# A change to a kernel

A Trainium2 kernel in Tile. Each change is traced through the code before it is run; then its result is given, and at the end why.

## The inputs

From the reference program:

~~~python
D_MODEL = 1024
BATCH = 1
SEQ = 512
DEPTH = 2
N_A = DEPTH // 2
N_B = DEPTH - N_A
HG_HEADS = 8
HG_EXPAND = 128
HG_FDIM = HG_HEADS * HG_EXPAND
HG_HEAD_V = D_MODEL // HG_HEADS
HG_CHUNK = 64
DA_HEADS = 8
DA_HEAD_DIM = D_MODEL // (2 * DA_HEADS)
DA_V_DIM = 2 * DA_HEAD_DIM
DA_QDIM = DA_HEADS * 2 * DA_HEAD_DIM
DA_VDIM_TOTAL = DA_HEADS * DA_V_DIM
Q_BLOCK = 128
REL_BUCKETS = 32
REL_MAX_DIST = 128
D_FF = 2816
CONV_W = 3
EPS = 1e-6
kernel_name = 'yoco_hgrn2_diffattn_convffn'
_drawn_inputs = setup_inputs
def setup_inputs(seed: int = 0) -> dict:
    key = jax.random.key(seed)
    ks = jax.random.split(key, 22)
    def nrm(k, shape, scale):
        return jax.random.normal(k, shape, jnp.float32) * scale
    def gain(k, shape):
        return 1.0 + nrm(k, shape, 0.02)
    D = D_MODEL
    return {
        'x': nrm(ks[0], (BATCH, SEQ, D), 1.0),
        'a_w_in': nrm(ks[1], (N_A, D, 3 * HG_FDIM + HG_HEADS * HG_HEAD_V), D ** -0.5),
        'a_w_out': nrm(ks[2], (N_A, HG_HEADS * HG_HEAD_V, D), (HG_HEADS * HG_HEAD_V) ** -0.5),
        'a_gnorm': gain(ks[3], (N_A, HG_HEADS * HG_HEAD_V)),
        'a_lb_logits': nrm(ks[4], (N_A + 1, HG_FDIM), 0.5),
        'b_w_q': nrm(ks[5], (N_B, D, DA_QDIM), D ** -0.5),
        'b_w_o': nrm(ks[6], (N_B, DA_VDIM_TOTAL, D), DA_VDIM_TOTAL ** -0.5),
        'b_lam_q1': nrm(ks[7], (N_B, DA_HEAD_DIM), 0.1),
        'b_lam_k1': nrm(ks[8], (N_B, DA_HEAD_DIM), 0.1),
        'b_lam_q2': nrm(ks[9], (N_B, DA_HEAD_DIM), 0.1),
        'b_lam_k2': nrm(ks[10], (N_B, DA_HEAD_DIM), 0.1),
        'b_subln': gain(ks[11], (N_B, DA_V_DIM)),
        'kv_norm': gain(ks[12], (D,)),
        'kv_w': nrm(ks[13], (D, DA_QDIM + DA_VDIM_TOTAL), D ** -0.5),
        'rel_table': nrm(ks[14], (REL_BUCKETS, DA_HEADS), 0.5),
        'norm_mix': gain(ks[15], (DEPTH, D)),
        'norm_ffn': gain(ks[16], (DEPTH, D)),
        'ffn_w_up': nrm(ks[17], (DEPTH, D, 2 * D_FF), D ** -0.5),
        'ffn_conv_w': nrm(ks[18], (DEPTH, CONV_W, 2 * D_FF), CONV_W ** -0.5),
        'ffn_conv_b': nrm(ks[19], (DEPTH, 2 * D_FF), 0.02),
        'ffn_w_down': nrm(ks[20], (DEPTH, D_FF, D), D_FF ** -0.5),
        'final_norm': gain(ks[21], (D,)),
    }
def setup_inputs(seed=0):
    import zlib
    import numpy as np
    out = dict(_drawn_inputs(seed))
    spreads = {}
    factors = {'a_gnorm': 4.178,
     'b_lam_k1': 24.272,
     'b_lam_q2': 21.912,
     'b_lam_k2': 33.955,
     'b_subln': 24.53,
     'kv_norm': 4.083,
     'norm_ffn': 2.907,
     'final_norm': 7.537,
     'b_lam_q1': 8.0,
     'ffn_conv_b': 2.777}
    for name, (base, spread) in spreads.items():
        noise = np.random.default_rng([zlib.crc32(name.encode()), seed]).standard_normal(out[name].shape)
        drawn = base * np.exp(spread * noise) if base else spread * noise
        out[name] = __import__('jax').numpy.asarray(drawn.astype(out[name].dtype))
    for name, factor in factors.items():
        out[name] = (out[name] * factor).astype(out[name].dtype)
    return out
~~~

## The kernel

This version passes the check below. Parts that the changes do not touch are left out, as marked.

~~~python
import math
from collections import deque
from contextlib import ExitStack
import numpy as np
import concourse.bass as bass
import concourse.tile as tile
from concourse import mybir
from concourse._compat import with_exitstack
F32 = mybir.dt.float32
F32R = mybir.dt.float32r
I32 = mybir.dt.int32
AF = mybir.ActivationFunctionType
ALU = mybir.AluOpType
AX = mybir.AxisListType
PSUM = bass.MemoryType.PSUM
P = 128
T = 512
D = 1024
KD = D // P
NH = 8
DFF = 2816
KF = DFF // P
EPS = 1e-6
KB, QB = 6, 3
ORDERED = {mybir.EngineType.PE, mybir.EngineType.DVE, mybir.EngineType.Activation, mybir.EngineType.Pool}
U0, U1, U2, U3 = 8, 2, 3, 1
class Trunk:
    def __init__(self, tc, a, o):
        self.tc, self.nc, self.a, self.o = tc, tc.nc, a, o
    def enter(self, ctx):
        tc = self.tc
        self.cp = ctx.enter_context(tc.tile_pool(name="const", bufs=1))
        self.wp = ctx.enter_context(tc.tile_pool(name="weights", bufs=3))
        self.xp = ctx.enter_context(tc.tile_pool(name="xsplit", bufs=2 * KD))
        self.sp = ctx.enter_context(tc.tile_pool(name="small", bufs=2))
        self.dp = ctx.enter_context(tc.tile_pool(name="scratch", bufs=1, space=bass.MemoryType.DRAM))
    def const(self, shape, name, src=None, dt=F32):
        t = self.cp.tile(shape, dt, tag=name, name=name)
        if src is not None:
            self.nc.sync.dma_start(t, src)
        return t
    def split(self, x, hi, lo, gain=None):
        nc = self.nc
        if gain is None:
            i = nc.scalar.copy(hi, x)
            j = nc.vector.tensor_tensor(lo, x, hi.bitcast(F32), ALU.subtract)
        else:
            i = nc.scalar.activation(hi, x, AF.Identity, scale=gain)
            j = nc.vector.scalar_tensor_tensor(lo, x, gain, hi.bitcast(F32), ALU.mult, ALU.subtract)
        self.last = (i.ins, j.ins)
    def x_split(self, n, g, pool=None):
        pool = pool or self.xp
        g = None if g is None else self.gain(g, n)
        hi = pool.tile([P, T], F32R, tag="xs", name=f"xh{n}", bufs=2 * KD)
        lo = pool.tile([P, T], F32R, tag="xs", name=f"xl{n}", bufs=2 * KD)
        self.split(self.x[n], hi, lo, g)
        return hi, lo
    def stage(self, src, width=1024, gain=None, k0=0, cols=P):
        st = self.wp.tile([P, 1024], F32, tag="wst", name="wst", bufs=3)
        self.nc.sync.dma_start(st[:, :width], src)
        if gain is not None:
            n = width // cols
            w = st[:, :width].rearrange("p (k c) -> p k c", k=n)
            g = self.gains[:, gain, k0:k0 + n].unsqueeze(2).broadcast_to([P, n, cols])
            self.nc.gpsimd.tensor_tensor(w, w, g, ALU.mult)
        return st
    def weight_tiles(self):
        return (self.wp.tile([P, 1024], F32R, tag="whi", name="whi"),
                self.wp.tile([P, 1024], F32R, tag="wlo", name="wlo"))
    def weight_split(self, st, width=1024):
        hi, lo = self.weight_tiles()
        self.split(st[:, :width], hi[:, :width], lo[:, :width])
        return hi, lo
    def weights(self, src, width=1024):
        return self.weight_split(self.stage(src, width), width)
    def mm3(self, out, s, m, start, stop):
        mm = self.nc.tensor.matmul
        mm(out, s[0], m[0], start=start, stop=False)
        mm(out, s[0], m[1], start=False, stop=False)
        mm(out, s[1], m[0], start=False, stop=stop)
    def banks(self, ctx, name, **tags):
        self.ps = ctx.enter_context(self.tc.tile_pool(name=f"ps_{name}", bufs=1, space=PSUM, reuse_waits="tile"))
        self.tags = tags
    def bank(self, tag="mm"):
        n, size = self.tags[tag]
        return self.ps.tile([P, size * T], F32, tag=tag, name=tag, bufs=n)
    def proj(self, ps, w, xs, ks, first=0, last=KD - 1):
        hi, lo = w[0], w[1]
        for k in ks:
            j = k - w[2] if len(w) > 2 else k
            c = slice(j * P, (j + 1) * P)
            self.mm3(ps, (hi[:, c], lo[:, c]), xs[k], k == first, k == last)
    def proj_first(self, items, xs, last, between=()):
        for n, (ps, w) in enumerate(items):
            self.proj(ps, w, xs, range(last))
            if n < len(between):
                between[n]()
        for ps, w in items:
            self.proj(ps, w, xs, [last])
    def norm_steps(self, acc, name, tag):
        got = []
        return (lambda: got.append(self.sums(acc, tag)),
                lambda: got.append(self.rstd(got[0], name, tag))), got
    def sq_add(self, acc, x, first):
        nc = self.nc
        if first:
            nc.scalar.activation(acc, x, AF.Square)
        else:
            sq = self.sp.tile([P, T], F32, tag="sq", name="sq", bufs=2)
            nc.scalar.activation(sq, x, AF.Square)
            nc.vector.tensor_tensor(acc, acc, sq, ALU.add)
    def rsqrt_steps(self, out, ms, n):
        v, sp = self.nc.vector, self.sp
        def tmp(dt=F32):
            return sp.tile([P, 4], dt, tag="rs", name="rs", bufs=18)[:, :n]
        i = tmp(I32)
        steps = [lambda: v.tensor_scalar(i, ms.bitcast(I32), -0.5, float(0x5F3759DF), ALU.mult, ALU.add)]
        def newton(r, rn):
            t, u = tmp(), tmp()
            return [lambda: v.scalar_tensor_tensor(t, r, -0.5, ms, ALU.mult, ALU.mult),
                    lambda: v.tensor_tensor(u, t, r, ALU.mult),
                    lambda: v.scalar_tensor_tensor(rn, u, 1.5, r, ALU.add, ALU.mult)]
# ... lines 123 to 128 left out
    def rsqrt(self, out, ms, n):
        for step in self.rsqrt_steps(out, ms, n):
            step()
    def sums(self, acc, tag, chunks=range(4)):
        ss = self.bank(tag)
        for c in chunks:
            self.nc.tensor.matmul(ss[:, c:c + 1], acc[:, c * P:(c + 1) * P], self.ones[:, 0:1], start=True, stop=True)
        return ss
    def rstd(self, ss, name, tag, n=D):
        nc, sp = self.nc, self.sp
        ms = sp.tile([P, 4], F32, tag="rms", name=f"rms_{name}")
        nc.vector.tensor_scalar(ms, ss[:, 0:4], 1.0 / n, EPS, ALU.mult, ALU.add)
        rc = sp.tile([P, 4], F32, tag="rcol", name=f"rcol_{name}")
        self.rsqrt(rc, ms, 4)
        dg = sp.tile([P, 4, P], F32, tag="rdiag", name=f"rdiag_{name}", bufs=1)
# ... lines 144 to 147 left out
        rb = sp.tile([P, T], F32, tag="rbc", name=f"rbc_{name}")
        nc.scalar.copy(rb, rb_ps)
        return rb, rc
    def setup(self):
        nc, a = self.nc, self.a
        nc.scalar.preload_act_table_set("sigmoid_and_others")
        self.gains = self.cp.tile([P, 7, KD], F32, tag="gains", name="gains")
        nc.scalar.dma_start(self.gains, a["gains"])
        self.x = [self.const([P, T], f"x{n}") for n in range(KD)]
        self.ones = self.const([P, P], "ones")
        nc.gpsimd.memset(self.ones, 1.0)
    def setup_rest(self):
        nc, a = self.nc, self.a
        pk = self.cp.tile([P, 497], F32, tag="pack", name="pack")
        nc.scalar.dma_start(pk, a["pack"])
        self.ident = pk[:, 0:128]
        self.lbl = pk[:, 128:144].rearrange("p (r h) -> p r h", r=2)
        self.cw = pk[:, 144:408].rearrange("p (l i n) -> p l i n", l=2, i=3)
        self.cb = pk[:, 408:496].rearrange("p (l n) -> p l n", l=2)
        self.subg = pk[:, 496:497]
        self.mask = self.cp.tile([P, 144], I32, tag="mask", name="mask")
        nc.scalar.dma_start(self.mask, a["c_mask"])
    def gain(self, which, n):
        return self.gains[:, which, n:n + 1]
    def hgrn(self, start, xs, acc, on_tile):
        tc, nc, a, sp = self.tc, self.nc, self.a, self.sp
        v, s = nc.vector, nc.scalar
        with ExitStack() as ctx:
            hp = ctx.enter_context(tc.tile_pool(name="hgrn", bufs=1))
# ... lines 177 to 187 left out
            dl = hp.tile([P, NH], F32, tag="dl", name="dl")
            v.tensor_tensor(dl, self.lbl[:, 0], self.lbl[:, 1], ALU.subtract)
            lb = hp.tile([P, NH], F32, tag="lb", name="lb")
            om = hp.tile([P, NH], F32, tag="om", name="om")
            s.activation(lb, dl, AF.Sigmoid)
            s.activation(om, dl, AF.Sigmoid, scale=-1.0)
            scd = [hp.tile([P, 4, P], F32, tag=f"scd{i}", name=f"scd{i}") for i in range(2)]
            sd = [hp.tile([P, 4, 32], F32, tag=f"sd{i}", name=f"sd{i}") for i in range(2)]
            for t in scd + sd:
                nc.gpsimd.memset(t, 0.0)
            oacc = hp.tile([P, T], F32, tag="oacc", name="oacc")
            ys = [(hp.tile([P, T], F32R, tag=f"yh{h}", name=f"yh{h}"),
                   hp.tile([P, T], F32R, tag=f"yl{h}", name=f"yl{h}")) for h in range(NH)]
            def big(tag, name, bufs):
                return hp.tile([P, T], F32, tag=tag, name=name, bufs=bufs)
            def project(n):
                w = self.weights(a["w_fqg"][n])
                ps = self.bank("mm")
                self.proj(ps, w, xs, range(KD))
                return ps
            def values(qt):
                ws = [self.weights(a["w_i"][qt, hf]) for hf in range(2)]
                vt = hp.tile([P, 4, 256], F32, tag="vt", name="vt", bufs=2)
# ... lines 211 to 220 left out
            def prep(h, f_ps, q_ps):
# ... lines 222 to 227 left out
                F = big("F", "F", 1)
# ... lines 229 to 235 left out
                r1 = hp.tile([P, 10, P], F32, tag="r1", name="r1", bufs=2)
# ... lines 237 to 244 left out
                suf = hp.tile([P, 2, P], F32, tag="suf", name="suf")
                tot = hp.tile([P, P], F32, tag="tot", name="tot")
# ... lines 247 to 250 left out
                kv_, k4v = by4(ks[1]), by4(k4)
                s.copy(k4v[:, 3], kv_[:, 3])
                v.tensor_tensor(k4v[:, 2], kv_[:, 2], F4[:, 3], ALU.mult)
                v.tensor_tensor(k4v[:, 0:2], kv_[:, 0:2], suf, ALU.mult)
                ks[4] = k4
                r2 = hp.tile([P, 7, 32, 4], F32, tag="r2", name="r2", bufs=1)
# ... lines 257 to 264 left out
                su2 = hp.tile([P, 2, 32], F32, tag="su2", name="su2")
                tot16 = hp.tile([P, 32], F32, tag="tot16", name="tot16")
# ... lines 267 to 270 left out
                k16 = big("K", "k16", KB)
                s.copy(by16(k16)[:, 3], by16(k4)[:, 3])
                v.tensor_tensor(by16(k16)[:, 2], by16(k4)[:, 2], bc4(t4[:, 3]), ALU.mult)
                v.tensor_tensor(by16(k16)[:, 0:2], by16(k4)[:, 0:2], bc4(su2), ALU.mult)
                ks[16] = k16
                qs = {16: big("Q", "q16", QB)}
                q16v = by16(qs[16])
                s.copy(q16v[:, 0], r2[:, 0])
                for i_, ty in ((1, 1), (2, 4), (3, 6)):
                    v.tensor_tensor(q16v[:, i_], r2[:, ty], bc4(t4[:, 0]), ALU.mult)
                b, tt = 16, tot16
                while b < 128:
# ... lines 283 to 286 left out
                    qn, kn = big("Q", f"q{2 * b}", QB), big("K", f"k{2 * b}", KB)
                    s.copy(half(qn)[:, 0], half(qs[b])[:, 0])
                    v.tensor_tensor(half(qn)[:, 1], half(qs[b])[:, 1], bcb(tv[:, 0]), ALU.mult)
                    s.copy(half(kn)[:, 1], half(ks[b])[:, 1])
                    v.tensor_tensor(half(kn)[:, 0], half(ks[b])[:, 0], bcb(tv[:, 1]), ALU.mult)
                    tn = hp.tile([P, n], F32, tag=f"tot{2 * b}", name=f"tot{2 * b}")
# ... lines 293 to 296 left out
            def intra(h, vt, r1, r2, qs, ks, tt):
                mm = nc.tensor.matmul
                pa = self.bank("at")
                for bk in range(16):
                    c, g = bk // 4, bk % 4
                    st = slice(32 * bk, 32 * bk + 32)
                    row = slice(32 * g, 32 * g + 32)
                    mm(pa[row, c * P:c * P + 80], ks[1][:, st], r1[:, :, 8 * bk:8 * bk + 8],
                       start=True, stop=True, tile_position=(0, 32 * g))
                    mm(pa[row, c * P + 80:c * P + 128], ks[4][:, st], r2[:, 1:7, 2 * bk:2 * bk + 2, :],
                       start=True, stop=True, tile_position=(0, 32 * g))
                pb = self.bank("at")
# ... lines 309 to 325 left out
                kt = hp.tile([P, 3 * P], F32, tag="kt", name="kt")
                s.copy(kt, pk[:, 0:3 * P])
                pv = self.bank("at")
                for c in range(3):
                    mm(ch(pv, c), ch(kt, c), vh(c), start=True, stop=True)
                S = hp.tile([P, 3, P], F32, tag="S", name="S")
                s.copy(S[:, 0], ch(pv, 0))
                for c in (1, 2):
                    v.scalar_tensor_tensor(S[:, c], S[:, c - 1], tt[:, c:c + 1], ch(pv, c), ALU.mult, ALU.add)
# ... lines 335 to 343 left out
                def put(dst, m, src):
                    m = m.unsqueeze(1).broadcast_to([P, 4] + list(m.shape)[1:])
                    v.copy_predicated(dst, m, src)
# ... lines 347 to 356 left out
                for g in range(4):
                    row = slice(32 * g, 32 * g + 32)
                    s.copy(sct[row, :, 32 * g:32 * g + 32], sdt[row])
                for g in range(2):
                    row = slice(64 * g, 64 * g + 32)
                    s.copy(sct[row, :, 64 * g + 32:64 * g + 64],
                           pb[row, 64:192].rearrange("p (c o) -> p c o", c=4))
                s.copy(sct[0:64, :, 64:128], pb[0:64, 192:448].rearrange("p (c o) -> p c o", c=4))
                po = self.bank("at")
                for j in range(4):
# ... lines 367 to 370 left out
            def gate(h, g_ps):
                ge, sg = big("tmp", "ge", 4), big("tmp", "sg", 4)
                v.tensor_tensor(ge, g_ps, rb, ALU.mult)
                s.activation(sg, ge, AF.Sigmoid)
                gg = big("gg", "gg", 2)
                v.tensor_tensor(gg, ge, sg, ALU.mult)
                return gg
            def keep(h, po):
                o = big("o", "o", 2)
                self.sq_add(oacc, po, h == 0)
                s.copy(o, po)
                return o
            def readout(h, o, gg):
                y = big("tmp", "y", 4)
                v.scalar_tensor_tensor(y, o, self.gain(6, h), gg, ALU.mult, ALU.mult)
                self.split(y, *ys[h])
# ... lines 387 to 402 left out
            readout(NH - 1, o[NH - 1], gg[1])
            steps, got = self.norm_steps(oacc, "o", "at")
            self.residual(a["w_ao"], ys, KD, on_tile, lambda: got[1][0], True, between=steps,
                          extra=[self.bank("at") for _ in range(2)])
    def residual(self, w_src, ys, kt, on_tile, rb=None, late=False, extra=(), between=(), final=None):
        v = self.nc.vector
        def finish(n, ps):
            if rb is not None:
                t = self.sp.tile([P, T], F32, tag="res", name="res", bufs=1)
                v.tensor_tensor(t, ps, rb(), ALU.mult)
                v.tensor_tensor(self.x[n], self.x[n], t, ALU.add)
            else:
                v.tensor_tensor(self.x[n], self.x[n], ps, ALU.add)
            on_tile(n)
        n0 = 0
        if late:
            n0 = 3
            banks = (list(extra) + [self.bank() for _ in range(n0)])[:n0]
            items = [(banks[n], self.weights(w_src[n])) for n in range(n0)]
            self.proj_first(items, ys, kt - 1, between)
            for n in range(n0):
                finish(n, items[n][0])
        for n in range(n0, KD):
            if final is not None and n == KD - 1:
                self.last_tile(w_src[n], ys, kt, *final)
                break
# ... lines 429 to 434 left out
    def last_tile(self, w_src, ys, kt, acc, out):
        nc, v, sp = self.nc, self.nc.vector, self.sp
        ws = []
        for k0 in range(0, kt, 8):
            wd = min(8, kt - k0)
            ws.append(self.weights(w_src[:, k0 * P:(k0 + wd) * P], wd * P))
        x = self.x[KD - 1]
        def product(ps, half, ks):
            t = slice(half * 256, half * 256 + 256)
            for k in ks:
                hi, lo = ws[k // 8]
                c = slice(k % 8 * P, k % 8 * P + P)
                self.mm3(ps[:, :256], (hi[:, c], lo[:, c]), (ys[k][0][:, t], ys[k][1][:, t]), k == 0, k == kt - 1)
        def squares(ps, half):
            t = slice(half * 256, half * 256 + 256)
            v.tensor_tensor(x[:, t], x[:, t], ps[:, :256], ALU.add)
            sq = sp.tile([P, T], F32, tag="sq", name="sq", bufs=2)
            nc.scalar.activation(sq[:, t], x[:, t], AF.Square)
            v.tensor_tensor(acc[:, t], acc[:, t], sq[:, t], ALU.add)
        def factor(half):
            ss = self.sums(acc, "mm", (2 * half, 2 * half + 1))
            ms = sp.tile([P, 4], F32, tag="rms", name="rms_fin")
            v.tensor_scalar(ms[:, :2], ss[:, 2 * half:2 * half + 2], 1.0 / D, EPS, ALU.mult, ALU.add)
            rc = sp.tile([P, 4], F32, tag="rcol", name="rcol_fin")
            self.rsqrt(rc[:, :2], ms[:, :2], 2)
            dg = sp.tile([P, 4, P], F32, tag="rdiag", name="rdiag_fin", bufs=1)
            for c in range(2):
                v.tensor_scalar(dg[:, c], self.ident, rc[:, c:c + 1], None, ALU.mult)
            return dg
        def finish(half, dg):
            t = slice(half * 256, half * 256 + 256)
            rb_ps = self.bank()
            nc.tensor.matmul(rb_ps[:, :256], self.ones, dg[:, 0:2].rearrange("p c t -> p (c t)"), start=True, stop=True)
            rb = sp.tile([P, T], F32, tag="rbc", name="rbc_fin")
            nc.scalar.copy(rb[:, :256], rb_ps[:, :256])
            for n0 in range(0, KD, 2):
                y = self.xp.tile([P, 2, 256], F32, tag="xs", name="fin", bufs=2 * KD)
                for n in (n0, n0 + 1):
                    if n in (3, 6):
                        g = self.xp.tile([P, T], F32, tag="xs", name="fing", bufs=2 * KD)
                        nc.scalar.activation(g[:, :256], self.x[n][:, t], AF.Identity, scale=self.gain(5, n))
                        nc.gpsimd.tensor_tensor(y[:, n - n0], g[:, :256], rb[:, :256], ALU.mult)
                    else:
                        v.scalar_tensor_tensor(y[:, n - n0], self.x[n][:, t], self.gain(5, n), rb_ps[:, :256],
                                               ALU.mult, ALU.mult)
                (nc.sync if n0 % 4 else nc.scalar).dma_start(
                    out[n0:n0 + 2, :, t].rearrange("n p t -> p n t"), y)
        first, second = self.bank(), self.bank()
        product(first, 0, range(kt))
        squares(first, 0)
        product(second, 1, range(8))
        dg = factor(0)
# ... lines 487 to 490 left out
    def ffn(self, layer, xs, acc, on_tile, final=None):
        tc, nc, a = self.tc, self.nc, self.a
        v, s = nc.vector, nc.scalar
        with ExitStack() as ctx:
            fp = ctx.enter_context(tc.tile_pool(name=f"ffn{layer}", bufs=1, reuse_waits="tile"))
            self.banks(ctx, f"ffn{layer}", mm=(8, 1))
            us = [fp.tile([P, T + 2], F32, tag=f"u{i}", name=f"u{i}") for i in range(3)]
            for u in us:
                nc.gpsimd.memset(u[:, 0:2], 0.0)
            hid = [(fp.tile([P, T], F32R, tag=f"hh{j}", name=f"hh{j}"),
                    fp.tile([P, T], F32R, tag=f"hl{j}", name=f"hl{j}")) for j in range(KF)]
            count = 0
            def conv(ps, n):
                nonlocal count
                u = us[count % 3]
                count += 1
                w = lambda i: self.cw[:, layer, i, n:n + 1]
                v.tensor_tensor(u[:, 2:], ps, rb, ALU.mult)
                c = fp.tile([P, T], F32, tag="c", name="c", bufs=3)
                s.activation(c, u[:, 2:], AF.Identity, bias=self.cb[:, layer, n:n + 1], scale=w(2))
                v.scalar_tensor_tensor(c, u[:, 1:T + 1], w(1), c, ALU.mult, ALU.add)
                v.scalar_tensor_tensor(c, u[:, 0:T], w(0), c, ALU.mult, ALU.add)
                return c
            def pair(j, pg, pv):
                cg = conv(pg, j)
                s.activation(cg, cg, AF.Silu)
                cv = conv(pv, KF + j)
                v.tensor_tensor(cv, cv, cg, ALU.mult)
                self.split(cv, *hid[j])
            up = a["w_up"][layer]
            first = [(self.bank("mm"), self.weights(up[n])) for n in range(3)]
            steps, got = self.norm_steps(acc, f"f{layer}", "mm")
            self.proj_first(first, xs, KD - 1, steps)
            rb = got[1][0]
            ps3 = self.bank("mm")
            self.proj(ps3, self.weights(up[3]), xs, range(KD))
            pair(0, first[0][0], first[1][0])
            pair(1, first[2][0], ps3)
            for j in range(2, KF):
                pp = []
                for n in (2 * j, 2 * j + 1):
                    ps = self.bank("mm")
                    self.proj(ps, self.weights(up[n]), xs, range(KD))
                    pp.append(ps)
                pair(j, *pp)
            self.residual(a["w_down"][layer], hid, KF, on_tile, final=final)
    def bias_vector(self):
        nc, a = self.nc, self.a
        tab = self.sp.tile([P, T], F32, tag="sq", name="btab", bufs=2)
        nc.scalar.dma_start(tab[0:32, 0:NH + 384], a["rel"])
        u = self.sp.tile([P, T], F32, tag="sq", name="bvec", bufs=2)
        nc.scalar.dma_start(u[0:NH, 0:384], a["c_neg"])
        ps = self.bank("at")
        nc.tensor.matmul(ps[:NH, :384], tab[0:32, 0:NH], tab[0:32, NH:NH + 384], start=True, stop=True)
        nc.vector.tensor_tensor(u[0:NH, 0:384], u[0:NH, 0:384], ps[:NH, :384], ALU.add)
        self.bdram = self.dp.tile([NH, 384], F32, tag="bdram", name="bdram")
        nc.sync.dma_start(self.bdram, u[0:NH, 0:384])
    def attention(self, xkv, acc, on_tile):
# ... lines 549 to 551 left out
        with ExitStack() as ctx:
            ap = ctx.enter_context(tc.tile_pool(name="attn", bufs=2, reuse_waits="tile"))
            self.banks(ctx, "attn", mm=(2, 1), sc=(4, 1), tp=(1, 1), po=(1, 1))
            anti = ap.tile([P, P], F32, tag="anti", name="anti", bufs=1)
            nc.sync.dma_start(anti, a["c_anti"])
            def minus_lambda():
                lm = ap.tile([64, 4], F32, tag="lm", name="lm", bufs=1)
                nc.sync.dma_start(lm, a["lam"])
                pr = ap.tile([64, 2], F32, tag="lmp", name="lmp", bufs=1)
                v.tensor_tensor(pr, lm[:, 0:4:2], lm[:, 1:4:2], ALU.mult)
                pl = self.bank("tp")
                mm(pl[:, 0:2], self.ones[0:64, :], pr, start=True, stop=True)
                e = ap.tile([P, 2], F32, tag="lme", name="lme", bufs=1)
                s.activation(e, pl[:, 0:2], AF.Exp)
                d = ap.tile([P, 1], F32, tag="lmd", name="lmd", bufs=1)
                v.tensor_tensor(d, e[:, 1:2], e[:, 0:1], ALU.subtract)
                lam = ap.tile([P, 1], F32, tag="lam", name="lam", bufs=1)
                v.tensor_scalar(lam, d, -LAMBDA_INIT, None, ALU.add)
                return lam
            nbs = {}
            def bias(h0):
                nb = nbs[h0 // 2] = ap.tile([P, 2, T], F32, tag="nb", name="nb")
                nc.gpsimd.memset(nb[:, :, 0:256], 0.0)
                hk = ap.tile([P, 2, 256], F32, tag="hk", name="hk", bufs=1)
                for i in range(2):
                    row = self.bdram[h0 + i, 0:256]
                    nc.sync.dma_start(hk[:, i], bass.AP(row.tensor, row.offset, [[1, P], [1, 256]]))
                def spread():
                    pb = self.bank("tp")
                    mm(pb, anti, hk.rearrange("p i x -> p (i x)"), start=True, stop=True)
                    s.copy(nb[:, :, 256:T], pb.rearrange("p (i x) -> p i x", i=2))
                return spread
            class Load:
                def __init__(me, src, gain=None, width=1024, k0=0, cols=P):
                    me.src, me.gain, me.width, me.k0, me.cols = src, gain, width, k0, cols
                def stage(me):
                    me.st = self.stage(me.src, me.width, me.gain, me.k0, me.cols)
                def divide(me):
                    me.w = self.weight_split(me.st, me.width)
            half = KD // 2
            def out_load(n, k0):
                return Load(a["w_o"][n, :, k0 * P:(k0 + half) * P], width=half * P)
            K = [[Load(a["w_kq"][2 * h], 2)] for h in range(NH)]
            Q = [[Load(a["w_kq"][2 * h + 1], 3)] for h in range(NH)]
            V = [[Load(a["w_v"][p, hf], 2, 1024, 4 * hf, 256) for hf in range(2)] for p in range(NH // 2)]
            O = [[out_load(n, k0) for n in range(KD)] for k0 in (0, half)]
            order = [*K[0], *Q[0], *K[1], *V[0], *Q[1]]
            for p in range(1, NH // 2):
                order += [*K[2 * p], *Q[2 * p], *K[2 * p + 1], *Q[2 * p + 1], *V[p]]
            order += O[0] + O[1]
            staged, ready, live, todo = deque(), deque(), [], deque(order)
            def stage_next(most=3):
                while todo and len(staged) < most:
                    staged.append(todo.popleft())
                    staged[-1].stage()
            def split_next():
                if staged and len(live) + len(ready) < 3:
                    ready.append(staged.popleft())
                    ready[-1].divide()
            def take(load):
                assert ready and ready[0] is load
                live.append(ready.popleft())
                return load.w
            for n in range(3):
                stage_next(1)
                split_next()
            stage_next(2)
            first = [(self.bank("sc"), take(w[0])) for w in (K[0], Q[0])]
            steps, got = self.norm_steps(acc, "n1", "sc")
            self.proj_first(first, xkv, KD - 1, steps)
            live.clear()
            rb, rc = got[1]
            rbq = ap.tile([P, T], F32, tag="rbq", name="rbq", bufs=1)
            v.tensor_scalar(rbq, rb, -0.125, None, ALU.mult)
            ys = [(ap.tile([P, T], F32R, tag=f"yh{h}", name=f"yh{h}", bufs=1),
                   ap.tile([P, T], F32R, tag=f"yl{h}", name=f"yl{h}", bufs=1)) for h in range(NH)]
            lam = minus_lambda()
            bias(0)()
            side, chain = deque(), deque()
            def some(most=1):
                for queue, most in ((side, most), (chain, 3)):
                    for _ in range(min(most, len(queue))):
                        queue.popleft()()
            lower, upper = slice(0, 64), slice(64, 128)
            parts = ((lower, upper), (upper, lower))
            qs, ks, vs = {}, {}, {}
            def evac(ps, by):
                t = ap.tile([P, T], F32, tag="kq", name="kq")
                v.tensor_tensor(t, ps, by, ALU.mult)
                return t
            def queries(h, ps):
                q = evac(ps, rbq)
                t = qs[h] = ap.tile([P, 2, T], F32R, tag="qs", name="qs")
                for c, (own, other) in enumerate(parts):
                    side.append(lambda c=c, own=own: s.copy(t[own, c], q[own]))
                for c, (own, other) in enumerate(parts):
                    side.append(lambda c=c, own=own, other=other:
                                v.tensor_tensor(t[other, c], q[own], t[own, c].bitcast(F32), ALU.subtract))
            def keys(h, ps):
                k = evac(ps, rb)
                hi = ap.tile([P, 2, T], F32R, tag="kh", name="kh")
                lo = ap.tile([P, T], F32R, tag="kl", name="kl")
                ks[h] = hi, lo
                def high(c, own, other):
                    s.copy(hi[own, c], k[own])
                    if h:
                        nc.gpsimd.tensor_copy(hi[other, c], k[own])
                    else:
                        s.copy(hi[other, c], k[own])
                for c, (own, other) in enumerate(parts):
                    side.append(lambda c=c, own=own, other=other: high(c, own, other))
                for c, (own, other) in enumerate(parts):
                    side.append(lambda c=c, own=own:
                                v.tensor_tensor(lo[own], k[own], hi[own, c].bitcast(F32), ALU.subtract))
            def product(load, done):
                ps, (hi, lo) = self.bank(), take(load)
                for k in range(KD):
                    c = slice(k * P, (k + 1) * P)
                    self.mm3(ps, (hi[:, c], lo[:, c]), xkv[k], k == 0, k == KD - 1)
                    if k == KD - 1:
                        live.remove(load)
                        done(ps)
                    yield k
            def values(p, js):
                if js[0] == 0:
                    for load in V[p]:
                        take(load)
                    vs[p] = ap.tile([P, 4, 256], F32, tag="vt", name="vt")
                for j in js:
                    ps = self.bank()
                    tk = slice(j * P, (j + 1) * P)
                    for k in range(KD):
                        hi, lo = V[p][k // 4].w
                        c = slice((k % 4) * 256, (k % 4) * 256 + 256)
                        self.mm3(ps[:, :256], (xkv[k][0][:, tk], xkv[k][1][:, tk]), (hi[:, c], lo[:, c]),
                                 k == 0, k == KD - 1)
                        if k == KD - 1:
                            s.activation(vs[p][:, j], ps[:, :256], AF.Identity, scale=rc[:, j:j + 1])
                            if j == 3:
                                for load in V[p]:
                                    live.remove(load)
                        if k % 2:
                            yield 4 * (j % 2) + k // 2
            def add(n, ps):
                v.tensor_tensor(self.x[n], self.x[n], ps, ALU.add)
            def out_product(n):
                load = O[0][n]
                ps, w = self.bank(), take(load)
                for k in range(half):
                    self.proj(ps, w, ys, [k], 0, half - 1)
                    if k == half - 1:
                        live.remove(load)
                        add(n, ps)
                    yield k
            late = []
            def late_product(n):
                load = O[1][n]
                late.append((n, self.bank("sc" if n < 2 else "mm"), take(load) + (half,), load))
                for k in range(half, KD - 1):
                    self.proj(late[-1][1], late[-1][2], ys, [k], half, KD - 1)
                    yield k - half
            def pair(p):
                yield from product(K[2 * p][0], lambda ps: keys(2 * p, ps))
                yield from product(Q[2 * p][0], lambda ps: queries(2 * p, ps))
                yield from product(K[2 * p + 1][0], lambda ps: keys(2 * p + 1, ps))
                yield from product(Q[2 * p + 1][0], lambda ps: queries(2 * p + 1, ps))
                yield from values(p, range(4))
            def products():
                yield from product(K[1][0], lambda ps: keys(1, ps))
                yield from values(0, (0, 1))
                yield from product(Q[1][0], lambda ps: queries(1, ps))
                yield from values(0, (2, 3))
                for p in range(1, NH // 2):
                    yield from pair(p)
                for n in range(KD):
                    yield from out_product(n)
                for n in range(3):
                    yield from late_product(n)
            work = products()
            def units(n, most=1):
                for _ in range(n):
                    k = next(work, None)
                    if k is None:
                        return
                    if k in (1, 2):
                        stage_next()
                    some(most)
            blocks, heads = {}, {}
            def scores(b):
                h, i = divmod(b, 4)
                if i == 0:
                    heads[h] = [ap.tile([P, 2, 4], F32, tag="sums", name="sums"),
                                ap.tile([P, 4], F32, tag="r0", name="r0"),
                                ap.tile([P, 4], F32, tag="oms", name="oms")]
                n = (i + 1) * P
                oi = slice(i * P, n)
                sc = [self.bank("sc")[:, :n] for c in range(2)]
                st = ap.tile([P, 2], F32, tag="stat", name="stat", bufs=4)
                pt = ap.tile([P, 2, T], F32, tag="p", name="p")
                for c in range(2):
                    row = slice(64 * c, 64 * c + 64)
                    mm(sc[c], qs[h][:, c, oi], ks[h][0][:, c, 0:n], start=True, stop=False)
                    mm(sc[c], qs[h][row, c, oi], ks[h][1][row, 0:n], start=False, stop=True)
                for c in range(2):
                    v.tensor_tensor_reduce(sc[c], sc[c], nbs[h // 2][:, h % 2, T - n:], 1.0, 3e38, ALU.add, ALU.min,
                                           st[:, c:c + 1])
                    s.activation(pt[:, c, :n], sc[c], AF.Exp, bias=st[:, c:c + 1], scale=-1.0,
                                 accum_out=heads[h][0][:, c, i:i + 1])
                blocks[b] = pt
            def weigh(b):
                h, i = divmod(b, 4)
                n = (i + 1) * P
                sums, r0 = heads[h][:2]
                pt = blocks.pop(b)
                r1 = ap.tile([P, 2], F32, tag="r1", name="r1", bufs=4)
                v.reciprocal(r1[:, 0:1], sums[:, 1, i:i + 1])
                v.reciprocal(r0[:, i:i + 1], sums[:, 0, i:i + 1])
                v.scalar_tensor_tensor(r1[:, 1:2], sums[:, 0, i:i + 1], r1[:, 0:1], lam, ALU.mult, ALU.mult)
                at = blocks[b] = ap.tile([P, T], F32, tag="at", name="at")
                v.scalar_tensor_tensor(at[:, :n], pt[:, 1, :n], r1[:, 1:2], pt[:, 0, :n], ALU.mult, ALU.add)
            def turn(b):
                n = (b % 4 + 1) * P
                at = blocks.pop(b)
                tp = self.bank("tp")
                for j in range(b % 4 + 1):
                    nc.tensor.transpose(tp[:, j * P:(j + 1) * P], at[:, j * P:(j + 1) * P], self.ident)
                aT = blocks[b] = ap.tile([P, T], F32, tag="aT", name="aT")
                s.copy(aT[:, :n], tp[:, :n])
            def gather(b):
                h, i = divmod(b, 4)
                aT = blocks.pop(b)
                sums, r0, ms = heads[h][:3]
                if i == 0:
                    heads[h].append(self.bank("po"))
                po = heads[h][3]
                oi = slice(i * P, (i + 1) * P)
                for j in range(i + 1):
                    mm(po[:, oi], aT[:, j * P:(j + 1) * P], vs[h // 2][:, j, (h % 2) * P:(h % 2 + 1) * P],
                       start=(j == 0), stop=(j == i))
                sq = self.sp.tile([P, T], F32, tag="sq", name="sq", bufs=2)
                s.activation(sq[:, :P], po[:, oi], AF.Square, scale=r0[:, i:i + 1], accum_out=ms[:, i:i + 1])
            def close(h):
                sums, r0, ms, po = heads.pop(h)
                o = ap.tile([P, T], F32, tag="o", name="o")
                me = ap.tile([P, 4], F32, tag="ome", name="ome")
                r = ap.tile([P, 4], F32, tag="or", name="or")
                by_token = o.rearrange("p (i x) -> p i x", i=4)
                def turn_back():
                    tp = self.bank("tp")
                    for i in range(4):
                        oi = slice(i * P, (i + 1) * P)
                        nc.tensor.transpose(tp[:, oi], o[:, oi], self.ident)
                    hi, lo = ys[h]
                    s.activation(hi, tp, AF.Identity, scale=self.subg2)
                    v.scalar_tensor_tensor(lo, tp, self.subg2, hi.bitcast(F32), ALU.mult, ALU.subtract)
                s.copy(o, po)
                chain.append(lambda: v.tensor_scalar(me, ms, 1.0 / P, EPS, ALU.mult, ALU.add))
                chain.extend(self.rsqrt_steps(r, me, 4))
                chain.append(lambda: v.tensor_tensor(r, r, r0, ALU.mult))
                chain.append(lambda: v.tensor_tensor(by_token, by_token, r.unsqueeze(2).broadcast_to([P, 4, P]),
                                                     ALU.mult))
                return turn_back
            with tc.manual_schedule(engines=ORDERED):
                keys(0, first[0][0])
                queries(0, first[1][0])
                some(8)
                units(2)
                split_next()
                units(2)
                split_next()
                units(U0 - 4)
                for b in range(-2, 4 * NH):
                    h, i = divmod(b + 2, 4)
                    if h < NH:
                        if i == 0 and h % 2 == 1 and h < NH - 1:
                            spread = bias(h + 1)
                        if i == 2 and h % 2 == 1 and h < NH - 1:
                            spread()
                        scores(b + 2)
                    units(U1, 0)
                    if 0 <= b + 1 < 4 * NH:
                        weigh(b + 1)
                    if b < 0:
                        split_next()
                        units(U2 + U3)
                        continue
                    turn(b)
                    split_next()
                    units(U2)
                    gather(b)
                    if b % 4 == 1 and b > 1:
                        back()
                    if len(ready) < 2:
                        split_next()
                    if b % 4 == 3:
                        back = close(b // 4)
                    units(U3)
                for _ in range(2):
                    split_next()
                    units(3)
                units(1000)
                while side or chain:
                    some()
                back()
                for n, ps, w, load in late:
                    self.proj(ps, w, ys, [KD - 1], half)
                    live.remove(load)
                    add(n, ps)
                    split_next()
                    on_tile(n)
                    stage_next()
                for n in range(len(late), KD):
                    ps, w = self.bank(), take(O[1][n])
                    self.proj(ps, w + (half,), ys, range(half, KD), half)
                    live.remove(O[1][n])
                    add(n, ps)
                    split_next()
                    on_tile(n)
                    stage_next()
LAMBDA_INIT = 0.8 - 0.6 * math.exp(-0.3 * 1)
def build(tc, a, o, stop=None):
    nc = tc.nc
    with ExitStack() as ctx:
# ... lines 875 to 877 left out
        def stage(g):
            acc = t.sp.tile([P, T], F32, tag="acc", name="acc")
            xs = []
            def on_tile(n):
                if g is not None:
                    xs.append(t.x_split(n, None if g == "plain" else g))
                t.sq_add(acc, t.x[n], n == 0)
            return xs, acc, on_tile
        xs, acc, _ = stage(0)
        st = [t.wp.tile([P, 1024], F32, tag="wst", name="wst", bufs=3) for _ in range(2)]
        for what, n in (("x", 0), (0, 0), ("x", 1), (1, 0), ("x", 2), ("x", 3), (0, 1), (1, 1),
                        ("x", 4), ("x", 5), ("x", 6), ("x", 7)):
            if what == "x":
                nc.sync.dma_start(t.x[n], a["x_t"][n])
            else:
                c = slice(n * T, (n + 1) * T)
                nc.sync.dma_start(st[what][:, c], a["w_fqg"][what][:, c])
        raw = [t.weight_tiles() for _ in range(2)]
        for n in range(KD):
            xs.append(t.x_split(n, 0))
            if n in (0, 3):
                c = slice(0, T) if n == 0 else slice(T, 2 * T)
                for w, (hi, lo) in zip(st, raw):
                    t.split(w[:, c], hi[:, c], lo[:, c])
        def dump():
            for n in range(KD):
                nc.sync.dma_start(o["out_t"][n], t.x[n])
        nxt = stage(1)
        t.hgrn(raw, xs, acc, nxt[2])
        t.subg2 = t.const([P, 1], "subg2")
        nc.vector.tensor_scalar(t.subg2, t.subg, 1.0 - LAMBDA_INIT, None, ALU.mult)
        if stop == "x1":
            return dump()
        xs, acc, nxt = nxt[0], nxt[1], stage("plain")
        t.ffn(0, xs, acc, nxt[2])
        if stop == "x2":
            return dump()
        xs, acc, nxt = nxt[0], nxt[1], stage(4)
        t.attention(xs, acc, nxt[2])
        if stop == "x3":
            return dump()
        xs, acc, nxt = nxt[0], nxt[1], stage(None)
        t.ffn(1, xs, acc, nxt[2], (nxt[1], o["out_t"]))
def columns(vec):
    return np.ascontiguousarray(vec.reshape(-1, P).T)
def by_tile(w):
    k, n = w.shape
    return np.ascontiguousarray(w.reshape(k // P, P, n // P, P).transpose(2, 1, 0, 3).reshape(n // P, P, k))
def by_quarter(w):
    return np.ascontiguousarray(w.reshape(2, 4, P, 4, 256).transpose(3, 0, 2, 1, 4).reshape(4, 2, P, 1024))
def score_mask():
# ... lines 929 to 931 left out
    for y, (i, g) in enumerate(kinds):
        for n in range(8):
            if i == "q":
                m[:, y * 8 + n] = s == 4 * n + g
            else:
                m[:, y * 8 + n] = s == 4 * n + i - 1 - g
    kinds = [(1, 0), (2, 0), (3, 0), (2, 1), (3, 1), (3, 2)]
    for y, (i, g) in enumerate(kinds):
        for n in range(2):
            m[:, 80 + y * 8 + n * 4:80 + y * 8 + n * 4 + 4] = (s // 4 == 4 * n + i - 1 - g)[:, None]
    m[:, 128:144] = (s < 16)[:, None]
    return m
def t5_buckets():
# ... lines 945 to 988 left out
def kernel(**inputs):
# ... lines 990 to 993 left out
    a = {k[3:-5]: nc.dram_tensor(k, v.shape, mybir.dt.from_np(v.dtype), kind="ExternalInput").ap()
         for k, v in arrays.items()}
    out = nc.dram_tensor("out_0_dram", (KD, P, T), F32, kind="ExternalOutput").ap()
    with tile.TileContext(nc) as tc:
        build(tc, a, {"out_t": out})
    r = run_bass_kernel_spmd(nc, [arrays], core_ids=[0])
    got = np.asarray(r.results[0]["out_0_dram"]).reshape(D, T)
    return np.ascontiguousarray(got.T).reshape(1, T, D)
~~~

## The check

Each version is built for the chip and then run in the instruction-level simulator with its race detector on. The run must end, and the outputs must be finite and agree with the reference within bounds. A version can fail by a data race, a semaphore race, a deadlock, NaN or inf, wrong values, a read of memory that it has not written, or a refusal by the build. The simulator fills memory that was never written with NaN and refuses most reads of bytes that still belong to an earlier tile. Tile gives a tile its slot at its first write; tiles of one tag take their slots in the order in which the code first writes them, while other ready work may be reordered; a deadlock over slots is found when the kernel is built.

## Change 1, to the kernel above

~~~diff
--- before.py
+++ after.py
@@ -586,8 +586,12 @@
                     me.src, me.gain, me.width, me.k0, me.cols = src, gain, width, k0, cols
                 def stage(me):
                     me.st = self.stage(me.src, me.width, me.gain, me.k0, me.cols)
-                def divide(me):
-                    me.w = self.weight_split(me.st, me.width)
+                def high(me):
+                    me.w = self.weight_tiles()
+                    s.copy(me.w[0][:, :me.width], me.st[:, :me.width])
+                def low(me):
+                    c = slice(0, me.width)
+                    v.tensor_tensor(me.w[1][:, c], me.st[:, c], me.w[0][:, c].bitcast(F32), ALU.subtract)
             half = KD // 2
             def out_load(n, k0):
                 return Load(a["w_o"][n, :, k0 * P:(k0 + half) * P], width=half * P)
@@ -599,15 +603,22 @@
             for p in range(1, NH // 2):
                 order += [*K[2 * p], *Q[2 * p], *K[2 * p + 1], *Q[2 * p + 1], *V[p]]
             order += O[0] + O[1]
-            staged, ready, live, todo = deque(), deque(), [], deque(order)
+            staged, ready, lows, live, todo = deque(), deque(), deque(), [], deque(order)
             def stage_next(most=3):
                 while todo and len(staged) < most:
                     staged.append(todo.popleft())
                     staged[-1].stage()
-            def split_next():
+            def high_next():
                 if staged and len(live) + len(ready) < 3:
                     ready.append(staged.popleft())
-                    ready[-1].divide()
+                    ready[-1].high()
+                    lows.append(ready[-1].low)
+            def low_next():
+                while lows:
+                    lows.popleft()()
+            def split_next():
+                high_next()
+                low_next()
             def take(load):
                 assert ready and ready[0] is load
                 live.append(ready.popleft())
@@ -616,13 +627,6 @@
                 stage_next(1)
                 split_next()
             stage_next(2)
-            first = [(self.bank("sc"), take(w[0])) for w in (K[0], Q[0])]
-            steps, got = self.norm_steps(acc, "n1", "sc")
-            self.proj_first(first, xkv, KD - 1, steps)
-            live.clear()
-            rb, rc = got[1]
-            rbq = ap.tile([P, T], F32, tag="rbq", name="rbq", bufs=1)
-            v.tensor_scalar(rbq, rb, -0.125, None, ALU.mult)
             ys = [(ap.tile([P, T], F32R, tag=f"yh{h}", name=f"yh{h}", bufs=1),
                    ap.tile([P, T], F32R, tag=f"yl{h}", name=f"yl{h}", bufs=1)) for h in range(NH)]
             lam = minus_lambda()
@@ -635,12 +639,12 @@
             lower, upper = slice(0, 64), slice(64, 128)
             parts = ((lower, upper), (upper, lower))
             qs, ks, vs = {}, {}, {}
-            def evac(ps, by):
+            def evac(ps, scale=1.0):
                 t = ap.tile([P, T], F32, tag="kq", name="kq")
-                v.tensor_tensor(t, ps, by, ALU.mult)
+                v.scalar_tensor_tensor(t, ps, scale, rb, ALU.mult, ALU.mult)
                 return t
             def queries(h, ps):
-                q = evac(ps, rbq)
+                q = evac(ps, -0.125)
                 t = qs[h] = ap.tile([P, 2, T], F32R, tag="qs", name="qs")
                 for c, (own, other) in enumerate(parts):
                     side.append(lambda c=c, own=own: s.copy(t[own, c], q[own]))
@@ -648,16 +652,13 @@
                     side.append(lambda c=c, own=own, other=other:
                                 v.tensor_tensor(t[other, c], q[own], t[own, c].bitcast(F32), ALU.subtract))
             def keys(h, ps):
-                k = evac(ps, rb)
+                k = evac(ps)
                 hi = ap.tile([P, 2, T], F32R, tag="kh", name="kh")
                 lo = ap.tile([P, T], F32R, tag="kl", name="kl")
                 ks[h] = hi, lo
                 def high(c, own, other):
                     s.copy(hi[own, c], k[own])
-                    if h:
-                        nc.gpsimd.tensor_copy(hi[other, c], k[own])
-                    else:
-                        s.copy(hi[other, c], k[own])
+                    nc.gpsimd.tensor_copy(hi[other, c], k[own])
                 for c, (own, other) in enumerate(parts):
                     side.append(lambda c=c, own=own, other=other: high(c, own, other))
                 for c, (own, other) in enumerate(parts):
@@ -812,6 +813,11 @@
                                                      ALU.mult))
                 return turn_back
             with tc.manual_schedule(engines=ORDERED):
+                first = [(self.bank("sc"), take(w[0])) for w in (K[0], Q[0])]
+                steps, got = self.norm_steps(acc, "n1", "sc")
+                self.proj_first(first, xkv, KD - 1, steps)
+                live.clear()
+                rb, rc = got[1]
                 keys(0, first[0][0])
                 queries(0, first[1][0])
                 some(8)
@@ -836,13 +842,14 @@
                         units(U2 + U3)
                         continue
                     turn(b)
-                    split_next()
+                    high_next()
                     units(U2)
                     gather(b)
+                    low_next()
                     if b % 4 == 1 and b > 1:
                         back()
                     if len(ready) < 2:
-                        split_next()
+                        high_next()
                     if b % 4 == 3:
                         back = close(b // 4)
                     units(U3)
~~~

### Trace

1. The diff, hunk by hunk.
 - `Load.divide` becomes `high` (makes the `whi`/`wlo` tiles, ACT writes hi) and `low` (DVE writes lo from `st` and hi).
 - A `lows` deque is added; `split_next` becomes `high_next` plus `low_next`.
 - The first projection, norm steps and `rb, rc` move into `manual_schedule`; `rbq` goes.
 - `evac` becomes one `scalar_tensor_tensor` on a PSUM bank, a constant and `rb`.
 - Head 0's second key half is now copied by GpSimd.
 - In the block loop, `high_next()` precedes `units(U2)`, `low_next()` follows `gather(b)`, and the late `split_next` becomes `high_next`.

2. Operands of the new `evac`. `v.scalar_tensor_tensor(t, ps, scale, rb, ALU.mult, ALU.mult)` has one PSUM tensor input (`ps`), an SBUF one (`rb`) and an immediate. The Trainium skill's page on PSUM allows VectorE one PSUM tensor input, so this is legal. The factor -0.125 is a power of two, so moving it between factors does not alter the rounding at normal magnitudes.

3. Is `rb` bound before use? `evac` and `values` read `rb` and `rc` as closures. `rb, rc = got[1]` now comes just before `keys(0, first[0][0])`, the first call that needs them. `minus_lambda()` and `bias(0)()` use `self.ones`, `anti`, `hk` and bank `tp`, not `rb`. The names are in order.

4. Head 0 through GpSimd: `nc.gpsimd.tensor_copy(hi[other, c], k[own])` is SBUF to SBUF, and `k` is evacuated before it. Its readers are the matmuls of `scores(0)` to `scores(3)`, emitted after `some(8)` has drained all four key items. Legal and ordered by Tile.

5. The low half is now separated from its high half by units of matmul work. The question is whether `take(load)`, followed by a `mm3` whose third matmul reads `s[1]`, can be emitted while `load.low` is still in `lows`. `take` checks only `ready[0] is load`; it does not look at `lows`. Counts are needed.

6. Unit numbering. `product` yields 8 times, `values` on two blocks 8 times, `out_product` 4 times (`half` = 4). Units 1–8 are K1, 9–16 V0, 17–24 Q1, 25–32 V0. Pair 1 takes 33–80 (K2 33, Q2 41, K3 49, Q3 57, V1 65), pair 2 81–128, pair 3 129–176. `out_product(0)` is 177–180 and `out_product(1)` starts at 181.

7. The prologue in `manual_schedule` runs 8 units, using `split_next`, so V0a and V0b have both halves. Trips b=-2 and b=-1 run 6 units each, also with `split_next`; Q1 is complete in b=-2. Each later trip runs 2+3+1 units, so trip b begins at unit 21+6b.

8. First trips.
 - b=0 (21–26): live is V0a, V0b, Q1 at `high_next`, so nothing happens. Unit 24 removes Q1. After `gather`, the late `high_next` divides K2; its low stays pending.
 - b=1 (27–32): no take occurs; `low_next` emits K2's low. Unit 32 empties live.
 - b=2 (33–38): unit 33 takes K2, complete. `high_next` makes ready [Q2]; units 35–37 belong to K2; `low_next` emits Q2's low. The late call leaves K3 pending.
 - b=3 (39–44): unit 40 ends K2; `high_next` divides Q3; unit 41 takes Q2, complete; K3 and Q3 lows follow `gather`. K3 is taken at 49.
 So far every take follows its low.

9. Middle trips.
 - b=4 leaves V1a pending; b=5 emits it. b=6 divides V1b and emits its low after unit 61.
 - b=7 (63–68) divides K4 with 0 live and 2 ready; unit 65 takes V1a and V1b, both complete; K4's low follows.
 - b=8 and b=9 are full at 3 and divide nothing. Unit 80 empties live at the end of b=9, with ready [K4] and staged [Q4, K5, Q5].
 - b=10 begins at unit 81 in b=2's state, with names one pair later. 48 units are 8 trips, so b=10–17 and b=18–25 repeat it. Eight-unit products leave enough distance.

10. Staging with a pending low: `wst` has 3 slots, and `stage_next` can ask for a fourth tile while one low still reads the first. In b=0 Q3's DMA and its Pool multiply wait for K2's low in b=1. Could a DVE instruction ahead of that low wait on the blocked Pool queue? In b=6 K3's staged Pool copy sits behind K5's multiply, while DVE's `lo[own]` reads `hi[own, c]`, written by ACT on the other partitions. The printed accesses are disjoint, and the `scores` that need the Pool copies come after the low. The printed lines show no cycle.

11. The end of the periodic part. By the same count, b=25 ends at unit 176 with live empty, ready [O[0][0]] and staged [O[0][1], O[0][2], O[0][3]]. b=26 begins at 177.
 - `scores(28)`, then `units(U1, 0)`: unit 177 takes O[0][0], whose low was emitted in b=23. Live 1, ready 0. Unit 178 finds staged full.
 - `turn(26)`, then `high_next()`: 1+0 < 3, so O[0][1] enters ready, ACT writes its hi, and `lows` is [O[0][1].low].
 - `units(U2)` is 179, 180, 181. Unit 180 has k=3=half-1: `live.remove(load)` and `add(0, ps)`. Unit 181 starts `out_product(1)`.

12. At unit 181 `take(load)` passes its assert, since `ready[0]` is O[0][1]. `self.proj(ps, w, ys, [k], 0, half - 1)` then issues `mm3` at k=0, and `mm(out, s[1], m[0], ...)` reads `hi, lo = w[0], w[1]`, the lo tile. The only writer, `v.tensor_tensor(me.w[1][:, c], ...)` in `low`, is emitted by `low_next()` after `gather(26)`, later in the program. Four-unit products are too short for the distance that eight-unit ones left.

13. Can Tile order the write first? Dependencies follow the traced order, so the later write is a write after that read, not its producer. Tile gives the lo tile its slot at its first write, which has not been traced when the matmul reads it. No line in `take`, `out_product` or `proj` flushes `lows`. The matmul therefore reads a tile without written contents.

14. Remaining places, briefly. The later `out_product` trips run with the same split and can repeat the fault, but come after it. The tail uses `split_next`, which flushes. The hidden part of `rstd` is partly left out and carries no weight here.

15. Weighing: the early read of O[0][1]'s lo half in trip b=26 follows from the Python order and occurs on every schedule. The staging wait of step 10 is only a possibility and shows no cycle. The forecast is a read of a tile before anything has written it; the residual doubt is whether the builder reports it as a refusal or a stall over the slot.

Verdict before the run: it reads memory that it has not written, or goes out of bounds (chance of passing: 4 in 100).

### Result

The version read memory that it had not written, or went out of bounds.

~~~text
RuntimeError: Attempt to read data for sbuf tensor wlo_8119 (id: 1276) accessed memory that's potentially conflicting with
  - wlo_7714 (line 69, 
~~~

## Trying a fix

Steps 11 to 13 found this: `wlo_8119` fits the lo tile of `O[0][1]`, read at unit 181 while unwritten, and `wlo_7714` is an earlier tile on its bytes; the message is cut after "line 69". `take` must emit a pending low, which covers every consumer.

~~~diff
--- before.py
+++ after.py
@@ -622,4 +622,6 @@
             def take(load):
                 assert ready and ready[0] is load
+                while load.low in lows:
+                    lows.popleft()()
                 live.append(ready.popleft())
                 return load.w
~~~

Every matmul on a load follows its `take`, which now writes the low half first; `lows` and `ready` share one order, so the `wlo` tiles keep theirs. Eight-unit products keep their deferral. Lows only move earlier, so no slot wait gets longer. The remaining risk is step 10: in b=3 and b=6 a Pool key copy waits behind a multiply whose `wst` slot needs a pending low, harmless only while partitions are tracked apart. Chance of passing: 84 in 100.

The patched version passed the check.

The run confirms that order and that the step 10 wait closes no cycle in the build; the patched version was not run on a chip. The patch cures the fault at every `take`. It gives up part of the deferral for the four-unit products and nothing before them. Of b=3, "harmless only while partitions are tracked apart" is false: the lo write at unit 43 reads column block 0, the waiting copy writes block 1.

## Why change 1 failed

The deciding rule is stated with the check: the simulator refuses most reads of bytes that still belong to an earlier tile, and a tile has its slot only from its first write. Before the change, `divide` wrote both halves in one call, so an entry in `ready` was complete. A chip (not run) would be harmed: nothing in the program puts the right lo values there before that matmul, so stale bytes would enter the product.

The trace in hindsight. The forecast was right, by the real cause. Steps 11 and 12 decided it and hold on a recount from the prologue on. Step 14's repeat also holds: unit 185 in b=27 takes O[0][2] with its low pending. The staging doubt of step 10 is settled for the build and simulator, since the patched version keeps that deferral in the eight-unit trips and ends. Step 15's doubt about a refusal or a stall is settled by the message. Step 14 set `rstd` aside as partly left out, and no finding rested on it.

To carry over. When one producing call is split into an early and a deferred part, check that the consumer's gate covers the deferred part, counting the trips where the work items become shorter, not only the periodic middle.
